# A change to a kernel

A Trainium2 kernel in Tile for eight cores. Each change is traced through the code before it is run; then its result is given, and at the end why.

## The inputs

From the reference program:

~~~python
D_MODEL = 1024
BATCH = 1
SEQ = 1024
DEPTH = 1
GRID_W = 64
CTX_LEN = 256
HEAD_DIM = 64
N_Q_HEADS = 12
N_KV_HEADS = 4
Q_PER_KV = N_Q_HEADS // N_KV_HEADS
ATTN_WIDTH = N_Q_HEADS * HEAD_DIM
KV_WIDTH = N_KV_HEADS * HEAD_DIM
N_FOURIER_GROUPS = 4
FOURIER_GROUP_DIM = 64
FOURIER_WIDTH = N_FOURIER_GROUPS * FOURIER_GROUP_DIM
MIX_WIDTH = FOURIER_WIDTH + ATTN_WIDTH
IN_WIDTH = FOURIER_WIDTH + ATTN_WIDTH + 2 * KV_WIDTH
Q_BLOCK = 128
ROPE_BASE = 10000.0
N_EXPERTS = 16
EC_CAPACITY_FACTOR = 2
D_EXPERT = 2048
N_MOD = 6
NORM_EPS = 1e-6
kernel_name = "hymba_fnet_gqa_ec_moe_dit"
_drawn_inputs = setup_float32
def setup_float32(seed: int = 0) -> dict:
    key = jax.random.key(0)
    ks = jax.random.split(key, 20)
    f32 = jnp.float32
    nrm = lambda k, shp, s: jax.random.normal(k, shp, f32) * s
    return {
        "x": nrm(ks[0], (BATCH, SEQ, D_MODEL), 1.0),
        "c": nrm(ks[1], (BATCH, D_MODEL), 1.0),
        "ctx": nrm(ks[2], (BATCH, CTX_LEN, D_MODEL), 1.0),
        "c_ctx": nrm(ks[3], (D_MODEL,), 1.0),
        "w_mod": nrm(ks[4], (DEPTH, D_MODEL, N_MOD * D_MODEL), 0.5 * D_MODEL ** -0.5),
        "b_mod": nrm(ks[5], (DEPTH, N_MOD * D_MODEL), 0.02),
        "norm_mix_g": 1.0 + nrm(ks[6], (DEPTH, D_MODEL), 0.1),
        "norm_ffn_g": 1.0 + nrm(ks[7], (DEPTH, D_MODEL), 0.1),
        "w_in": nrm(ks[8], (DEPTH, D_MODEL, IN_WIDTH), D_MODEL ** -0.5),
        "w_four": nrm(ks[9], (DEPTH, N_FOURIER_GROUPS, FOURIER_GROUP_DIM, FOURIER_GROUP_DIM), FOURIER_GROUP_DIM ** -0.5),
        "q_norm_g": 1.0 + nrm(ks[10], (DEPTH, HEAD_DIM), 0.1),
        "k_norm_g": 1.0 + nrm(ks[11], (DEPTH, HEAD_DIM), 0.1),
        "w_out": nrm(ks[12], (DEPTH, MIX_WIDTH, D_MODEL), MIX_WIDTH ** -0.5),
        "w_router": nrm(ks[13], (DEPTH, D_MODEL, N_EXPERTS), D_MODEL ** -0.5),
        "w_gate": nrm(ks[14], (DEPTH, N_EXPERTS, D_MODEL, D_EXPERT), D_MODEL ** -0.5),
        "w_up": nrm(ks[15], (DEPTH, N_EXPERTS, D_MODEL, D_EXPERT), D_MODEL ** -0.5),
        "w_down": nrm(ks[16], (DEPTH, N_EXPERTS, D_EXPERT, D_MODEL), D_EXPERT ** -0.5),
        "final_norm_g": 1.0 + nrm(ks[17], (D_MODEL,), 0.1),
    }
def setup_float32(seed=0):
    import zlib
    import numpy as np
    out = dict(_drawn_inputs(seed))
    spreads = {}
    factors = {'ctx': 8.0,
     'c_ctx': 3.504,
     'b_mod': 4.156,
     'norm_mix_g': 4.409,
     'norm_ffn_g': 3.05,
     'q_norm_g': 8.0,
     'k_norm_g': 8.0}
    for name, (base, spread) in spreads.items():
        noise = np.random.default_rng([zlib.crc32(name.encode()), seed]).standard_normal(out[name].shape)
        drawn = base * np.exp(spread * noise) if base else spread * noise
        out[name] = __import__('jax').numpy.asarray(drawn.astype(out[name].dtype))
    for name, factor in factors.items():
        out[name] = (out[name] * factor).astype(out[name].dtype)
    return out
def setup_inputs():
    return {k: jnp.asarray(v).astype(jnp.bfloat16) for k, v in setup_float32(0).items()}
~~~

## The kernel

This version passes the check below. Parts that the changes do not touch are left out, as marked.

~~~python
import numpy as np
import concourse.bass as bass
import concourse.tile as tile
from concourse import mybir
F32, F16, BF, I32 = mybir.dt.float32, mybir.dt.float16, mybir.dt.bfloat16, mybir.dt.int32
ALU = mybir.AluOpType
ACT = mybir.ActivationFunctionType
AX = mybir.AxisListType.X
GROUPS = [list(range(8))]
EPS = 1e-6
ALLAX = ("core_a", "core_b", "hbm")
def input_shard_spec():
    return {
        "c": (None, ALLAX),
        "c_ctx": (ALLAX,),
        "w_mod": (None, ALLAX, None),
        "w_four": (None, ("core_a", "core_b"), None, None),
        "w_gate": (None, ALLAX, None, None),
        "w_up": (None, ALLAX, None, None),
        "w_down": (None, ALLAX, None, None),
    }
def _rope_tables():
# ... lines 23 to 26 left out
    for ax, pos in ((0, t // 64), (1, t % 64)):
        ang = pos[:, None] * fr[None]
        o = 32 * ax
        c[:, o:o + 16] = np.cos(ang)
# ... lines 31 to 34 left out
def _bcast_dram(ap_row, n):
    return ap_row.partition_broadcast(n)
def kernel(tc, ins, outs):
    nc = tc.nc
    out = outs[0]
    V, S, P, T, SP = nc.vector, nc.scalar, nc.gpsimd, nc.tensor, nc.sync
    ident = np.eye(128)
    k = np.arange(128)
    m_, n_ = np.arange(1024)[:, None], np.arange(512)[None, :]
    ang = 2 * np.pi * ((m_ * n_) % 1024) / 1024.0
    ctab = np.concatenate([np.cos(ang) / 32, np.sin(ang) / 32], 1).astype(np.float16)
    a64 = 2 * np.pi * ((np.arange(64)[:, None] * np.arange(64)[None]) % 64) / 64.0
    cs64 = np.concatenate([np.cos(a64) / 8, -np.sin(a64) / 8], 1).astype(np.float16)
    sgn = np.stack([np.ones(128), 1.0 - 2.0 * (k & 1)]).astype(np.float32)[:, :, None]
    tok = 512 * (k[None, :, None] // 64) + 64 * np.arange(8)[:, None, None] + k[None, :, None] % 64
    tix = np.concatenate([np.full((8, 128, 16), -1024), np.broadcast_to(1023 - tok, (8, 128, 16))], 2).astype(np.int32)
    d_id32 = nc.inline_tensor(ident.astype(np.float32), name="c_id32")
    d_id16 = nc.inline_tensor(ident.astype(np.float16), name="c_id16")
    d_iota = nc.inline_tensor(np.tile(k[None], (128, 1)).astype(np.float16), name="c_iota")
# ... lines 54 to 65 left out
    with contextlib.ExitStack() as es:
        es.enter_context(with_ms)
        mp = es.enter_context(tc.tile_pool(name="m", bufs=1))
        tp = es.enter_context(tc.tile_pool(name="tmp", bufs=2))
        pp = es.enter_context(tc.tile_pool(name="ps", bufs=1, space=bass.MemoryType.PSUM))
        K = 1024
        def A(name, shape, dt, off):
            return mp.tile(shape, dt, name=name, offset=off)
        def big(nm):
            return pp.tile([128, 1024], F32, name=nm, tag="big", bufs=2)
        def big16(nm, dt):
            return pp.tile([128, 2048], dt, name=nm, tag="big", bufs=2)
        def sm(nm):
            return pp.tile([128, 512], F32, name=nm, tag="sm", bufs=4)
        def sm16(nm, dt):
            return pp.tile([128, 1024], dt, name=nm, tag="sm", bufs=4)
        cur = [160 * K]
        def PA(name, shape, dt):
            sz = int(np.prod(shape[1:])) * (4 if dt in (F32, I32) else 2)
            o = cur[0]
            cur[0] = o + (sz + 31) // 32 * 32
            return A(name, shape, dt, o)
# ... lines 88 to 106 left out
        _sm = [0]
        def SMC(n):
            o = _sm[0]
            _sm[0] += n
            assert _sm[0] <= 256
            return small[:, o:o + n]
# ... lines 113 to 144 left out
        def after(ld, target):
            tc.add_manual_dep(ld.ins, target.ins.name, mybir.DependencyInfo(mybir.DependencyClass.Sync, mybir.DependencyReason.DATA), reason="order")
# ... lines 147 to 152 left out
        c2 = tp.tile([128, 2], BF, name="c2", tag="c2", bufs=1)
        S.dma_start(c2[:, 0:1], ins["c"][0, :].unsqueeze(1))
        S.dma_start(c2[:, 1:2], ins["c_ctx"][:].unsqueeze(1))
        bm24 = tp.tile([24, 128], BF, name="bm24", tag="bm24", bufs=1)
        S.dma_start(bm24[0:16, :], ins["b_mod"][0, 0:2048].rearrange("(b p) -> b p", p=128))
        S.dma_start(bm24[16:24, :], ins["norm_mix_g"][0, :].rearrange("(b p) -> b p", p=128))
        xin = ins["x"][0]
        qkg = tp.tile([128, 2, 64], BF, name="qkg", tag="qkg", bufs=1)
# ... lines 161 to 170 left out
        P.memset(vf[:, :, 128:129], 1.0)
        eps_t = SMC(2)
        V.memset(eps_t[:, 0:1], EPS)
        V.memset(eps_t[:, 1:2], 64 * EPS)
        ss = SMC(10)
        rstd = SMC(10)
        def x_tile(t):
            pt = sm16(f"pxt{t}", BF)
            for kk in range(8):
                T.transpose(pt[:, 128 * kk:128 * kk + 128], x_sb[:, t, 128 * kk:128 * kk + 128], idbf[:])
            if t == 6:
                fst["pxt6"] = pt
                return
            if t == 0:
                fst['pxt0'] = pt
            else:
                V.tensor_copy(xT[:, :, 128 * t:128 * t + 128], pt[:].rearrange("p (k n) -> p k n", k=8))
        fst = {}
        def x_sq(t):
            junk = tp.tile([128, 1024], BF, name=f"junk{t}", tag="junk", bufs=2)
            S.activation(junk[:], x_sb[:, t, :], ACT.Square, accum_out=ss[:, t:t + 1])
        def x_rstd(a, b):
            S.activation(rstd[:, a:b], ss[:, a:b], ACT.Ln, scale=1.0 / 1024, bias=eps_t[:, 0:1])
            S.activation(rstd[:, a:b], rstd[:, a:b], ACT.Exp, scale=-0.5)
        cs = tp.tile([128, 2], F32, name="cs", tag="cs", bufs=1)
        S.activation(cs[:], c2[:], ACT.Exp, scale=-1.0)
        V.tensor_scalar(cs[:], cs[:], 1.0, None, ALU.add)
        V.reciprocal(cs[:], cs[:])
        V.tensor_tensor(cs[:], cs[:], c2[:], ALU.mult)
        c4 = tp.tile([128, 2, 2], F16, name="c4", tag="c4", bufs=1)
# ... lines 201 to 203 left out
        def warm0(n):
            pz = sm(f"pv{len(wz_)}")
            wz_.append(1)
            for _ in range(n):
                T.matmul(pz[:], idbf[:], wmod[:, 0:512], start=True, stop=True)
# ... lines 209 to 212 left out
        part1 = tp.tile([128, 32], F32, name="part1", tag="part1", bufs=1)
        ipart1 = V.tensor_reduce(part1[:].rearrange("p (b c) -> p b c", c=2), pm[:, 0:64].rearrange("p (b h c) -> p b c h", h=2, c=2), axis=AX, op=ALU.add)
        with tc.collective(replica_groups=GROUPS, shared_outs=[mod1[:]], sems=1, stream=f"s1") as cc:
            inc = cc.remote_dma_broadcast_einops(mod1[:], part1[:], remote_sem=cc.sems[0], repeat="R p f -> S p R f")
            cc.wait_inc(cc.sems[0], inc, acquire=[mod1[:]])
        gq = A("gq", [128, 2, 2, 64], F32, 52224)
        V.tensor_copy(gq[:, 0, 0, :], qkg[:, 0, :])
        V.tensor_scalar(gq[:, 1, 0, :], qkg[:, 1, :], 8.0, None, ALU.mult)
        gv = gq[:].rearrange("p k s (a f j) -> p k s a f j", a=2, f=2)
        for kq in range(2):
# ... lines 223 to 237 left out
        cs64t = tp.tile([64, 128], F16, name="cs64t", tag="cs64t", bufs=1)
        w4 = tp.tile([64, 64], BF, name="w4", tag="w4", bufs=1)
        sg = SMC(1)
        bm40 = tp.tile([40, 128], BF, name="bm40", tag="bm40", bufs=1)
        wrb = tp.tile([128, 8, 16], BF, name="wrb", tag="wrb", bufs=1)
# ... lines 243 to 250 left out
        SP.dma_start(gfin[:], _bcast_dram(ins["final_norm_g"][:], 128))
        Wg = [[None] * 4 for _ in range(2)]
        Wu = [[None] * 4 for _ in range(2)]
        Wd = [[None] * 4 for _ in range(2)]
        def load_gu(e, which, q, off):
            src = ins["w_gate" if which == 0 else "w_up"]
            t = A(f"w{which}_{e}_{q}", [128, 8, 512], BF, off)
            i = SP.dma_start(t[:], src[0, e].rearrange("(k p) f -> p k f", p=128)[:, :, 512 * q:512 * q + 512])
            (Wg if which == 0 else Wu)[e][q] = t
            return i
        def load_d(e, q, off):
            t = A(f"wd_{e}_{q}", [128, 4, 1024], BF, off)
            i = SP.dma_start(t[:], ins["w_down"][0, e].rearrange("(k p) d -> p k d", p=128)[:, 4 * q:4 * q + 4, :])
            Wd[e][q] = t
            return i
# ... lines 266 to 270 left out
        bcol = tp.tile([128, 24], F32, name="bcol", tag="bcol", bufs=1)
        V.tensor_copy(bcol[:], pb[:, 0:24])
        mcol = tp.tile([128, 16, 2], F32, name="mcolm", tag="mcolm", bufs=1)
        V.tensor_reduce(mcol[:], mod1[:].rearrange("p r (b c) -> p b c r", c=2), axis=AX, op=ALU.add)
        V.tensor_tensor(mcol[:], mcol[:], bcol[:, 0:16].unsqueeze(2).broadcast_to([128, 16, 2]), ALU.add)
        acol = tp.tile([128, 8, 2], F32, name="acol", tag="acol", bufs=1)
        V.scalar_tensor_tensor(acol[:], mcol[:, 8:16, :], 1.0, bcol[:, 16:24].unsqueeze(2).broadcast_to([128, 8, 2]), ALU.add, ALU.mult)
        sh4 = tp.tile([128, 8, 2, 2], F16, name="sh4", tag="sh4", bufs=1)
        V.tensor_copy(sh4[:, :, 0, :], mcol[:, 0:8, :])
# ... lines 280 to 283 left out
        for kk in range(8):
            S.activation(whi[:, kk, 0:256], win[:, kk, 0:256], ACT.Copy, scale=acol[:, kk, 0:1])
            V.scalar_tensor_tensor(wlo[:, kk, :], win[:, kk, 0:256], acol[:, kk, 0:1], whi[:, kk, 0:256], ALU.mult, ALU.subtract)
            if kk < 4:
                P.tensor_scalar(whi[:, kk, 256:384], win[:, kk, 256:384], acol[:, kk, 0:1], None, ALU.mult)
        for kk in range(4, 8):
            V.tensor_scalar(whi[:, kk, 256:384], win[:, kk, 256:384], acol[:, kk, 0:1], None, ALU.mult)
        S.copy(xT[:, :, 0:128], fst['pxt0'][:].rearrange('p (k n) -> p k n', k=8))
        S.copy(shw4[:], pw[0:4, 0:384])
# ... lines 293 to 299 left out
        def tabs(i2):
            for tab, s_ in ((tabS, 1), (tabC, 0)):
                P.tensor_tensor(tab[:, 2 * i2:2 * i2 + 2, 3, :], rope[:, 2 * i2:2 * i2 + 2, 64 * s_:64 * s_ + 64], gq[:, 1, s_, :].unsqueeze(1).broadcast_to([128, 2, 64]), ALU.mult)
                for t in range(2 * i2, 2 * i2 + 2):
                    P.tensor_tensor(tab[:, t, 0:3, :], rope[:, t:t + 1, 64 * s_:64 * s_ + 64].broadcast_to([128, 3, 64]), gq[:, 0, s_:s_ + 1, :].broadcast_to([128, 3, 64]), ALU.mult)
        tabs(0)
        win3 = win[:].rearrange("p k (a b) -> p k a b", b=128)
        for kk in range(8):
            P.tensor_scalar(whc[:, kk, :].rearrange("p (a b) -> p a b", a=2), win3[:, kk, 1:3, 64:128], acol[:, kk, 1:2], None, ALU.mult)
        def qkv(t):
            own, ctx = t < 4, t >= 8
# ... lines 311 to 328 left out
        def qev(t, ps):
            own, ctx = t < 4, t >= 8
            rs = rstd[:, t:t + 1]
            if own:
                V.scalar_tensor_tensor(qk[:, t, :], ps[:, 0:256], rs, shw[:, 0:256], ALU.mult, ALU.add)
            elif ctx:
                V.scalar_tensor_tensor(kraw[:, t - 4, :], ps[:, 0:64], rs, shw[:, 384:448], ALU.mult, ALU.add)
                V.scalar_tensor_tensor(vf[:, t, 64:128], ps[:, 64:128], rs, shw[:, 448:512], ALU.mult, ALU.add)
            else:
                V.scalar_tensor_tensor(kraw[:, t - 4, :], ps[:, 192:256], rs, shw[:, 192:256], ALU.mult, ALU.add)
            if not ctx:
                V.scalar_tensor_tensor(vf[:, t, 0:128], ps[:, 256:384], rs, shw[:, 256:384], ALU.mult, ALU.add)
        hss = [tp.tile([128, 8], F32, name=f"hs{i}", tag="hs", bufs=5) for i in range(5)]
        def rope_norm1(i, src, C, S_, n):
            N = 64 * n
# ... lines 344 to 350 left out
            def vw(a):
                return a.rearrange("p (m f j) -> p m f j", f=2, j=16)
# ... lines 353 to 355 left out
        def rope_norm1b(hs, sq, n):
            V.tensor_reduce(hs[:, 0:n], sq.rearrange("p (h d) -> p h d", d=64), axis=AX, op=ALU.add)
            S.activation(hs[:, 0:n], hs[:, 0:n], ACT.Ln, bias=eps_t[:, 1:2])
            S.activation(hs[:, 0:n], hs[:, 0:n], ACT.Exp, scale=-0.5)
        def rope_norm2(i, n):
            N = 64 * n
            co = 128 * max(i - 2, 0)
            hs, t1, t2 = hss[i], t1b[:, i % 2 if i < 2 else 0, co:co + N], t2b[:, co:co + N]
            V.tensor_tensor(t1, t1, t2, ALU.add)
            t13 = t1.rearrange("p (h d) -> p h d", d=64)
            V.tensor_tensor(t13, t13, hs[:, 0:n].unsqueeze(2).broadcast_to([128, n, 64]), ALU.mult)
            return t13
        def fl(ap):
            names = " ".join("abcdef"[:len(ap.shape) - 1])
            return ap.rearrange(f"p {names} -> p ({names})")
        def own1(i):
            return rope_norm1(i, fl(qk[:, 2 * i:2 * i + 2]), fl(tabC[:, 2 * i:2 * i + 2]), fl(tabS[:, 2 * i:2 * i + 2]), 8)
        def own2(i):
            t4 = rope_norm2(i, 8).rearrange("p (t h) d -> p t h d", h=4)
            for u in range(2):
                t = 2 * i + u
                S.copy(rxo[:, t, :, 0:64], t4[:, u])
                P.tensor_copy(rxo[:, t, 3, 65:128], t4[:, u, 3, 0:63])
                P.tensor_tensor(rxo[:, t, 0:3, 65:128], t4[:, u, 0:3, 0:63], rxo[:, t, 0:3, 0:63], ALU.subtract)
        def own3(i):
            pq = big16(f"pq{i}", F16)
            for u in range(2):
                for hd in range(4):
                    T.transpose(pq[:, 256 * hd + 128 * u:256 * hd + 128 * u + 128], rxo[:, 2 * i + u, hd, :], id16[:])
            S.copy(kTo[:, 256 * i:256 * i + 256], pq[:, 768:1024])
            if i:
                own3b(i, pq)
            return pq
        def own3b(i, pq):
            S.copy(qT[:, :, 256 * i:256 * i + 256], pq[:, 0:768].rearrange("p (h n) -> p h n", h=3))
        KG = [(0, 2), (2, 4), (4, 6)]
        def oth1(g):
            a, b = KG[g]
            return rope_norm1(2 + g, fl(kraw[:, a:b]), fl(tabCo[:, a:b]), fl(tabSo[:, a:b]), b - a)
        def oth2(g):
            a, b = KG[g]
            t13 = rope_norm2(2 + g, b - a)
            S.copy(rxk[:, a:b, 0:64], t13)
            P.tensor_copy(rxk[:, a:b, 65:128], t13[:, :, 0:63])
        def oth3(g):
            a, b = KG[g]
            pq = (sm16 if g == 1 else big16)(f"pqo{g}", F16)
            for u in range(a, b):
                T.transpose(pq[:, 128 * (u - a):128 * (u - a) + 128], rxk[:, u, :], id16[:])
            S.copy(kTx[:, 128 * a:128 * b], pq[:, 0:128 * (b - a)])
        def kTs(j):
            return kTo[:, 128 * j:128 * j + 128] if j < 4 else kTx[:, 128 * j - 512:128 * j - 384]
        Mcs = tp.tile([64, 128], F16, name="Mcs", tag="Mcs", bufs=1)
        def fourier_t():
            pM = sm("pM")
            T.matmul(pM[0:64, 0:64], cs64t[:, 0:64], w4[:], start=True, stop=True)
            T.matmul(pM[0:64, 64:128], cs64t[:, 64:128], w4[:], start=True, stop=True)
            pf = sm16("pf", F16)
            for t in range(8):
                T.transpose(pf[0:64, 128 * t:128 * t + 128], vf[:, t, 0:64], id16[:])
            fst["pf"] = pf
            fst["pM"] = pM
        def fourier_c():
            S.copy(Mcs[:], fst["pM"][0:64, 0:128])
            S.copy(fT[:], fst["pf"][0:64, :])
        def fourier_prep2():
            for u in range(2):
                pfc = sm(f"pfc{u}")
                for t in range(4 * u, 4 * u + 4):
                    T.matmul(pfc[:, 128 * (t - 4 * u):128 * (t - 4 * u) + 128], fT[:, 128 * t:128 * t + 128], Mcs[:], start=True, stop=True)
                S.activation(fcs[:, 4 * u:4 * u + 4, :].rearrange("p t n -> p (t n)"), pfc[:], ACT.Copy, scale=sg)
        o_tok = A("o_tok", [128, 4, 256], F16, 100 * K)
        w_out = ins["w_out"][0]
        ct = A("ct", [128, 8, 1024], F16, 16 * K)
        def mod2_mm():
            pm2 = sm("pm2")
            for b in range(32):
                T.matmul(pm2[:, 2 * b:2 * b + 2], wmod[:, 2048 + 128 * b:2176 + 128 * b], c4[:, :, 0], start=True, stop=True)
            fst['pm2'] = pm2
        def mod2_red():
            pm2 = fst['pm2']
            part2 = tp.tile([128, 32], F32, name="part2", tag="part2", bufs=1)
            V.tensor_reduce(part2[:], pm2[:, 0:64].rearrange("p (b h) -> p b h", h=2), axis=AX, op=ALU.add)
            fst["part2"] = part2
        def mod2_ag():
            part2 = fst["part2"]
            with tc.collective(replica_groups=GROUPS, shared_outs=[mod2p[:]], sems=1, stream=f"s2") as cc:
                inc = cc.remote_dma_broadcast_einops(mod2p[:], part2[:], remote_sem=cc.sems[0], repeat="R p f -> S p R f")
                cc.wait_inc(cc.sems[0], inc, acquire=[mod2p[:]])
        mqs = [tp.tile([128, 2, 4], F32, name=f"mq{hd}", tag="mq", bufs=3) for hd in range(3)]
        PTs, pos = {}, {}
        def warm(n):
            pz = sm(f"pz{len(wz_)}")
            wz_.append(1)
            for _ in range(n):
                T.matmul(pz[:], idbf[:], gfin[:, 0:512], start=True, stop=True)
        def q1(t):
            qev(t, qkv(t))
# ... lines 454 to 482 left out
        bcol2 = tp.tile([128, 40], F32, name="bcol2", tag="bcol2", bufs=1)
        V.tensor_copy(bcol2[:], pb2[:, 0:40])
        mcol2 = tp.tile([128, 32], F32, name="mcol2", tag="mcol2", bufs=1)
        imc2 = V.tensor_reduce(mcol2[:], mod2p[:].rearrange("p r b -> p b r"), axis=AX, op=ALU.add)
        V.tensor_tensor(mcol2[:], mcol2[:], bcol2[:, 0:32], ALU.add)
        g1c, sh2c, g2c = mcol2[:, 0:8], mcol2[:, 8:16], mcol2[:, 24:32]
        A2c = SMC(8)
        V.scalar_tensor_tensor(A2c, mcol2[:, 16:24], 1.0, bcol2[:, 32:40], ALU.add, ALU.mult)
        after(SP.dma_start(ct[:], d_ctab[:, :].rearrange("(t p) n -> p t n", p=128)), imc2)
        load_gu(0, 0, 0, 0)
        load_gu(0, 1, 0, 8 * K)
        onesb = tp.tile([128, 2], BF, name="onesb", tag="onesb", bufs=1)
# ... lines 495 to 527 left out
        def max_qt(hd, qt):
            mq = mqs[hd]
            pa = big(f"pa{hd}_{qt}")
            if qt < 4:
# ... lines 532 to 534 left out
                T.matmul(pa[:, 768:1024], qs, kTx[:, 0:256], start=True, stop=True)
                V.tensor_reduce(mq[:, 0, qt:qt + 1], pa[:], axis=AX, op=ALU.max)
            else:
                for u in range(4):
                    T.matmul(pa[:, 256 * u:256 * u + 256], qT[:, hd, 128 * u:128 * u + 128], kTx[:, 256:512], start=True, stop=True)
                V.tensor_reduce(mq[:, 1, :], pa[:].rearrange("p (q n) -> p q n", q=4), axis=AX, op=ALU.max)
        mns = [tp.tile([128, 4], F16, name=f"mn{hd}", tag="mn", bufs=3) for hd in range(3)]
        def max_fin1(hd):
            V.tensor_reduce(mns[hd][:], mqs[hd][:].rearrange("p a q -> p q a"), axis=AX, op=ALU.max, negate=True)
        def max_fin2(hd):
            pmr = sm(f"pmr{hd}")
            for qt in range(4):
                T.matmul(pmr[64:65, 128 * qt:128 * qt + 128], mns[hd][:, qt:qt + 1], id16[:], start=True, stop=True)
            S.copy(qT[64:65, hd, :], pmr[64:65, :])
        def st_tile(hd, j):
            if j == 0:
                PTs[hd] = A(f"PT{hd}", [128, 10, 512], F16, 64 * K + 10 * K * (hd % 2))
            pS = sm(f"pS{hd}_{j}")
            T.matmul(pS[:], kTs(j), qT[:, hd, :], start=True, stop=True)
            S.activation(PTs[hd][:, j, :], pS[:], ACT.Exp)
        def pv(hd, half):
            po = sm(f"po{hd}_{half}")
            for u in range(2):
                qt = 2 * half + u
                for kt in range(10):
                    T.matmul(po[:, 65 * u:65 * u + 65], PTs[hd][:, kt, 128 * qt:128 * qt + 128], vf[:, kt, 64:129], start=kt == 0, stop=kt == 9)
            return hd, 2 * half, 2, po
        def pv2(kts):
            if 0 in kts:
                pos[2] = big("po2")
            for kt in kts:
                for qt in range(4):
                    T.matmul(pos[2][:, 65 * qt:65 * qt + 65], PTs[2][:, kt, 128 * qt:128 * qt + 128], vf[:, kt, 64:129], start=kt == 0 and qt == 0, stop=kt == 9, skip_group_check=True)
        def evict(hd, q0, n, po):
            po4 = po[:, 0:65 * n].rearrange("p (q n) -> p q n", n=65)
            rc = tp.tile([128, 4, 1], F32, name=f"rc{hd}_{q0}", tag="rc", bufs=2)
            V.reciprocal(rc[:, 0:n], po4[:, :, 64:65])
            V.tensor_tensor(o_tok[:, q0:q0 + n, 64 * hd:64 * hd + 64], po4[:, :, 0:64], rc[:, 0:n].broadcast_to([128, n, 64]), ALU.mult)
        def fourier(bs):
            if 0 in bs:
                fst["py"] = sm("py")
            py = fst["py"]
            for b in bs:
                for a in range(8):
                    for u in range(2):
                        T.matmul(py[:, 64 * b:64 * b + 64], ct[:, a, 512 * u + 128 * b:512 * u + 128 * b + 128], fcs[:, a, 64 * u:64 * u + 64], start=(a == 0 and u == 0), stop=(a == 7 and u == 1))
        def fourier_ev():
            S.activation(o_tok[:, :, 192:256], fst["py"][:, 0:256].rearrange("p (b n) -> p b n", b=4), ACT.Copy, scale=sg)
        exs = [A(f"ex{c}", [128, 8, 64], F16, 120 * K + 1024 * c) for c in range(2)]
        mixT = [A(f"mixT{c}", [128, 8, 64], F16, 122 * K + 1024 * c) for c in range(2)]
        def send_o(c):
            ex, mx = exs[c], mixT[c]
            px = (sm16, big16)[c](f"px{c}", F16)
            for qt in range(4):
                T.transpose(px[:, 128 * qt:128 * qt + 128], o_tok[:, qt, 128 * c:128 * c + 128], id16[:])
            V.tensor_copy(ex[:].rearrange("p s j -> p (s j)"), px[:, 0:512])
            with tc.collective(replica_groups=GROUPS, shared_outs=[mx[:]], sems=1, stream=f"o{c}") as cc:
                inc = cc.remote_dma_broadcast_einops(mx[:], ex[:], remote_sem=cc.sems[0], rearrange="R p S j -> S p R j")
                cc.wait_inc(cc.sems[0], inc, acquire=[mx[:]])
        ob_ = {}
        def outproj(c, ds=range(8)):
            if c == 0 and 0 in ds:
                ob_["pO"] = [sm(f"pO{u}") for u in range(4)]
            for d in ds:
                for g in range(4):
                    ob_["i"] = T.matmul(ob_["pO"][d // 2][:, 128 * (d % 2):128 * (d % 2) + 128], wo[:, 2 * g + c, 128 * d:128 * d + 128], mixT[c][:, 2 * g:2 * g + 2, :].rearrange("p r j -> p (r j)"), start=(c == 0 and g == 0 and d % 2 == 0), stop=(c == 1 and g == 3), skip_group_check=True)
        def load_wo():
            wqv = w_out[256:1024, :].rearrange("(g r) d -> r g d", r=192)
            wo4 = wo[:].rearrange("p (g c) d -> p g c d", c=2)
            SP.dma_start(wo4[:, :, 0, :], wqv[0:128])
            SP.dma_start(wo4[0:64, :, 1, :], wqv[128:192])
            SP.dma_start(wo4[64:128, :, 1, :], w_out[0:256, :].rearrange("(g r) d -> r g d", r=64))
        def load_w0(q):
            load_gu(0, 0, q, 16 * K * q)
            load_gu(0, 1, q, 16 * K * q + 8 * K)
# ... lines 610 to 664 left out
        wr = tp.tile([128, 8, 16], F32, name="wr", tag="wr", bufs=1)
        wA = tp.tile([128, 8, 16], F32, name="wA", tag="wA", bufs=1)
# ... lines 667 to 669 left out
        P.tensor_copy(wr[:], wrb[:])
        P.tensor_tensor(wA[:], wr[:], A2c.unsqueeze(2).broadcast_to([128, 8, 16]), ALU.mult)
        st_tile(1, 8)
        max_fin2(2)
# ... lines 674 to 686 left out
        T.matmul(psw2[:, 0:16], one1[:], shr[:], start=True, stop=True)
        shwr = SMC(16)
        S.copy(shwr, psw2[:, 0:16])
        st_tile(2, 3)
# ... lines 691 to 714 left out
        def mix(d):
            V.scalar_tensor_tensor(x1T[:, d, :], ob_["pO"][d // 2][:, 128 * (d % 2):128 * (d % 2) + 128], g1c[:, d:d + 1], xoT[:, d, :], ALU.mult, ALU.add)
            S.activation(sqT[:, d, :], x1T[:, d, :], ACT.Square)
        def route(d):
            T.matmul(pL[:, 0:16], x1T[:, d, :], wA[:, d, :], start=d == 0, stop=d == 7)
        def sumsq(d):
            T.matmul(pQ[:, 0:1], sqT[:, d, :], onesb[:, 0:1], start=d == 0, stop=d == 7)
# ... lines 722 to 727 left out
        outproj(1, (6,))
        sumsq(1)
        route(1)
        outproj(1, (7,))
        mix(6)
        mix(7)
        route(2)
        sumsq(2)
        route(3)
        sumsq(3)
        route(4)
        sumsq(4)
        sumsq(5)
        route(5)
        sumsq(6)
        sumsq(7)
        s2 = SMC(1)
        S.activation(s2, pQ[:, 0:1], ACT.Ln, scale=1.0 / 1024, bias=eps_t[:, 0:1])
        route(6)
        route(7)
        px1h = [sm("px1a"), sm("px1b")]
        for d in range(8):
            T.transpose(px1h[d // 4][:, 128 * (d % 4):128 * (d % 4) + 128], x1T[:, d, :], id32[:])
        S.activation(s2, s2, ACT.Exp, scale=-0.5)
        lm = SMC(2)
        lg = SMC(16)
        V.scalar_tensor_tensor(lg, pL[:, 0:16], s2, shwr, ALU.mult, ALU.add)
        aff = tp.tile([128, 8, 4], F32, name="aff", tag="aff", bufs=1)
        V.tensor_reduce(lm[:, 0:1], lg, axis=AX, op=ALU.max, negate=True)
        S.activation(lg, lg, ACT.Exp, bias=lm[:, 0:1], accum_out=lm[:, 1:2])
        S.activation(xnb[:], px1h[1][:], ACT.Copy, scale=s2)
        V.reciprocal(lm[:, 1:2], lm[:, 1:2])
        lg3 = lg.rearrange("p (s f) -> p s f", f=2)
        P.tensor_scalar(aff[:, :, 2:4], lg3, lm[:, 1:2], None, ALU.mult)
        kf = SMC(16)
        V.tensor_scalar(kf, lg, lm[:, 1:2], 1e-30, ALU.mult, ALU.max)
        ki = kf.bitcast(I32)
        V.tensor_tensor(ki, ki, tixt[:, 0:16], ALU.bitwise_and)
        V.tensor_tensor(aff[:, :, 0:2].bitcast(I32), ki.rearrange("p (s f) -> p s f", f=2), tixt[:, 16:32].rearrange("p (s f) -> p s f", f=2), ALU.bitwise_or)
        V.tensor_scalar(xna[:], px1h[0][:], s2, None, ALU.mult)
        with tc.collective(replica_groups=GROUPS, shared_outs=[affo[:]], sems=1, stream=f"s4") as cc:
            inc = cc.remote_dma_broadcast_einops(affo[:], aff[:], remote_sem=cc.sems[0], rearrange="R p S f -> S p R f")
            cc.wait_inc(cc.sems[0], inc, acquire=[affo[:]])
        for u in range(2):
            S.copy(x1[:, 512 * u:512 * u + 512], px1h[u][:])
        for u in range(2):
            hv = h2all[:, :, 512 * u:512 * u + 512]
            with tc.collective(replica_groups=GROUPS, shared_outs=[hv], sems=1, stream=f"s5{u}") as cch:
                inch = cch.remote_dma_broadcast_einops(hv, (xna, xnb)[u][:], remote_sem=cch.sems[0], repeat="R p f -> S p R f")
                cch.wait_inc(cch.sems[0], inch, acquire=[hv])
        pzr = sm("pzr")
        for _ in range(3):
            T.matmul(pzr[:], idbf[:], gfin[:, 0:512], start=True, stop=True)
        oneh = A("oneh", [128, 8, 2, 128], BF, 156 * K)
        iaff = V.tensor_copy(rnk[:, 0, :].unsqueeze(2), affo[:, :, 0:1])
        aff2 = tp.tile([128, 8, 2, 2], BF, name="aff2", tag="aff2", bufs=1)
        gat = SMC(2)
        rsum = SMC(18)
        kc = SMC(8)
        kc0 = SMC(5)
        P.memset(kc0[:, 0:2], 192.0)
        P.memset(kc0[:, 2:5], 128.0)
        cmpi = {}
        for b in range(8):
            P.memset(kc[:, b:b + 1], 1023.0 - 128 * b)
        def rank_rows(e):
            if e == 0:
                pBh = [sm("pB0a"), sm("pB0b")]
            else:
                pB = big(f"pB{e}")
            for r in range(8):
                T.transpose(pBh[r // 4][:, 128 * (r % 4):128 * (r % 4) + 128] if e == 0 else pB[:, 128 * r:128 * r + 128], affo[:, r, e:e + 1].broadcast_to([128, 128]), id32[:])
            rowb = A(f"rowb{e}", [128, 1024], F32, (148 + 4 * e) * K)
            if e == 0:
                S.copy(rowb[:, 0:512], pBh[0][:])
                V.tensor_copy(rowb[:, 512:1024], pBh[1][:])
            else:
                S.copy(rowb[:], pB[:])
            return rowb
        def rank_cmp(e, rowb, ts=range(8)):
            Ms = {}
            for t in ts:
                M = A(f"M{e}_{t}", [128, 1024], BF, (128 + 2 * t if t < 5 else 132 + 2 * t) * K)
                if e == 0 and t < 3:
                    w_ = 1024 if t < 2 else 640
                    if t == 2:
                        V.tensor_scalar(M[:, 640:1024], rowb[:, 640:1024], affo[:, t, e:e + 1], 0.0, ALU.is_lt, ALU.add, accum_out=rsum[:, 16:17])
                    S.activation(M[:, 128 * t:w_], rowb[:, 128 * t:w_], ACT.Sign, scale=-1.0, bias=affo[:, t, e:e + 1], accum_out=rsum[:, t:t + 1])
                elif e == 0:
                    cmpi[t] = V.tensor_scalar(M[:, 384:1024], rowb[:, 384:1024], affo[:, t, e:e + 1], None, ALU.is_lt)
                else:
                    V.tensor_scalar(M[:, 128 * t:1024], rowb[:, 128 * t:1024], affo[:, t, e:e + 1], 0.0, ALU.is_lt, ALU.add, accum_out=rsum[:, 8 + t:9 + t])
                Ms[t] = M
            if e == 0:
                V.tensor_scalar(rsum[:, 16:17], rsum[:, 16:17], -1.0, 192.0, ALU.mult, ALU.add)
                V.tensor_scalar(rnk[:, 0, 0:3], rsum[:, 0:3], -0.5, 511.5, ALU.mult, ALU.add)
                V.tensor_tensor(rnk[:, 0, 2:3], rnk[:, 0, 2:3], rsum[:, 16:17], ALU.add)
            else:
                V.tensor_tensor(rnk[:, 1, :], kc, rsum[:, 8:16], ALU.subtract)
            return Ms
        def rank_cnt(e, Ms):
            pk = sm(f"pk{e}")
            if e == 0:
                pz0 = sm("pz0_")
            mms = [(t, i) for t in ([3, 0, 4, 5, 6, 1, 7, 2] if e == 0 else range(8)) for i in (range(max(t + 1, 1) if t < 3 or e else 3, 8))]
            prev = None
            for n, (t, i) in enumerate(mms):
                if e == 0 and t != prev and t in (3, 0, 4, 5, 6):
                    T.matmul(pz0[:], idbf[:], gfin[:, 0:512], start=True, stop=True)
                prev = t
                T.matmul(pk[:, i:i + 1], Ms[t][:, 128 * i:128 * i + 128], onesb[:, 1:2] if e == 0 and (t < 2 or t == 2 and i < 5) else onesb[:, 0:1], start=n == 0, stop=n == len(mms) - 1, skip_group_check=True)
            if e == 0:
                for n in range(3):
                    T.matmul(pz0[:], idbf[:], gfin[:, 0:512], start=True, stop=True)
                V.tensor_tensor(rnk[:, 0, 3:8], pk[:, 3:8], kc0, ALU.add)
                V.tensor_tensor(rnk[:, 0, 1:3], pk[:, 1:3], rnk[:, 0, 1:3], ALU.add)
            else:
                V.tensor_tensor(rnk[:, 1, 1:8], pk[:, 1:8], rnk[:, 1, 1:8], ALU.add)
            for t in range(8):
                V.tensor_scalar(oneh[:, t, e, :], iota[:], rnk[:, e, t:t + 1], None, ALU.is_equal)
        def dispatch(e):
            pDs = [sm(f"pD{e}_{hf}") for hf in range(2)]
            for t in range(8):
                for dd in range(4):
                    d = dd % 2
                    T.matmul(pDs[dd // 2][:, 128 * d:128 * d + 128], h2all[:, t, 128 * dd:128 * dd + 128], oneh[:, t, e, :], start=t == 0 and d == 0, stop=t == 7, skip_group_check=True)
            for hf in range(4):
                if hf < 2:
                    pD = pDs[hf]
                else:
                    pD = sm(f"pD{e}_{hf}")
                    for d in range(2):
                        for t in range(8):
                            dd = 2 * hf + d
                            T.matmul(pD[:, 128 * d:128 * d + 128], h2all[:, t, 128 * dd:128 * dd + 128], oneh[:, t, e, :], start=t == 0, stop=t == 7)
                for d in range(2):
                    dd = 2 * hf + d
                    if d:
                        S.activation(xeT[:, dd, 128 * e:128 * e + 128], pD[:, 128 * d:128 * d + 128], ACT.Identity, scale=A2c[:, dd:dd + 1], bias=sh2c[:, dd:dd + 1])
                    else:
                        V.tensor_scalar(xeT[:, dd, 128 * e:128 * e + 128], pD[:, 128 * d:128 * d + 128], A2c[:, dd:dd + 1], sh2c[:, dd:dd + 1], ALU.mult, ALU.add)
        def finish_route(e):
            pgt = sm(f"pgt{e}")
            for t in range(8):
                T.matmul(pgt[:, 0:2], oneh[:, t, e, :], aff2[:, t, :, e], start=t == 0, stop=t == 7)
            V.tensor_reduce(gat[:, e:e + 1], pgt[:, 0:2], axis=AX, op=ALU.add)
            pg = sm16(f"poh{e}", BF)
            for t in range(8):
                T.transpose(pg[:, 128 * t:128 * t + 128], oneh[:, t, e, :], idbf[:])
            V.tensor_copy(ohT[:, e, :], pg[:])
        hidT = [None, None]
        def gate_up(e, q):
            if q == 0:
                hidT[e] = hid0 if e == 0 else A("hidT1", [128, 16, 128], BF, h2o)
            pG = sm(f"pG{e}_{q}")
            pU = big(f"pU{e}_{q}")
            for f in range(4):
                for kk in range(8):
                    T.matmul(pG[:, 128 * f:128 * f + 128], Wg[e][q][:, kk, 128 * f:128 * f + 128], xeT[:, kk, 128 * e:128 * e + 128], start=kk == 0, stop=kk == 7)
            for f in range(4):
                for kk in range(8):
                    T.matmul(pU[:, 128 * f:128 * f + 128], Wu[e][q][:, kk, 128 * f:128 * f + 128], xeT[:, kk, 128 * e:128 * e + 128], start=kk == 0, stop=kk == 7)
            sg_t = tp.tile([128, 512], F32, name=f"sg{e}_{q}", tag="junk", bufs=2)
            S.activation(sg_t[:], pG[:], ACT.Silu)
            V.tensor_tensor(hidT[e][:, 4 * q:4 * q + 4, :].rearrange("p f s -> p (f s)"), sg_t[:], pU[:, 0:512], ALU.mult)
        rb0 = rank_rows(0)
        M0 = rank_cmp(0, rb0)
        for q in range(4):
            if q:
                load_gu(1, 0, q, 64 * K + 16 * K * q)
            i1 = load_gu(1, 1, q, 64 * K + 16 * K * q + 8 * K)
            if q == 0:
                after(i1, cmpi[7])
        g2r = A("g2r", [128, 1024], F16, xoff)
        pg2 = [sm(f"pg2{u}") for u in range(2)]
        rb1 = rank_rows(1)
        for kk in range(8):
            T.transpose(pg2[kk // 4][:, 128 * (kk % 4):128 * (kk % 4) + 128], g2c[:, kk:kk + 1].broadcast_to([128, 128]), id32[:])
        for u in range(2):
            S.copy(g2r[:, 512 * u:512 * u + 512], pg2[u][:])
        rank_cnt(0, M0)
        V.tensor_copy(aff2[:, :, 0, :], affo[:, :, 2:4])
        V.tensor_tensor(aff2[:, :, 1, :], affo[:, :, 2:4], aff2[:, :, 0, :], ALU.subtract)
        dispatch(0)
        M1 = rank_cmp(1, rb1)
        gate_up(0, 0)
        gate_up(0, 1)
        rank_cnt(1, M1)
        gate_up(0, 2)
        dispatch(1)
        gate_up(0, 3)
        for q in range(4):
            load_d(0, q, 128 * K + 8 * K * q)
        for e in range(2):
            finish_route(e)
        for q in range(4):
            load_d(1, q, 8 * K * q)
        for q in range(4):
            gate_up(1, q)
        ye = A("ye", [128, 2, 1024], BF, 64 * K)
        zall = A("zall", [128, 8, 1024], BF, 68 * K)
        rall = A("rall", [128, 8], F32, 86 * K)
        x2 = A("x2", [128, 1024], F32, 88 * K)
        zm = A("zm", [128, 1024], BF, 92 * K)
        oall = A("oall", [128, 8, 1024], BF, 96 * K)
        CH = [(0, 256), (256, 256), (512, 256), (768, 128), (896, 128)]
        fs = SMC(6)
        nh_ = SMC(1)
        P.memset(nh_, -0.5)
        rcv = {}
        def down(ci, es=(0, 1)):
            o, w = CH[ci]
            for e in es:
                pY = sm(f"pY{ci}_{e}")
                for f in range(16):
                    T.matmul(pY[:, 0:w], hidT[e][:, f, :], Wd[e][f // 4][:, f % 4, o:o + w], start=f == 0, stop=f == 15)
                S.activation(ye[:, e, o:o + w], pY[:, 0:w], ACT.Copy, scale=gat[:, e:e + 1])
        def combine(ci, act=False):
            o, w = CH[ci]
            po_ = 32 * K + o * 16
            part = A(f"part{ci}", [128, 8, w], BF, po_)
            recv = A(f"recv{ci}", [128, 8, w], BF, po_ + 16 * K)
            n = 512 // w
            for r0 in range(0, 8, n):
                pC = sm(f"pC{ci}_{r0}")
                for r in range(r0, r0 + n):
                    for e in range(2):
                        T.matmul(pC[:, w * (r - r0):w * (r - r0) + w], ohT[:, e, 128 * r:128 * r + 128], ye[:, e, o:o + w], start=e == 0, stop=e == 1)
                (S.copy if act or (r0 // n) % 2 else V.tensor_copy)(part[:, r0:r0 + n, :].rearrange("p r w -> p (r w)"), pC[:, 0:n * w])
            with tc.collective(replica_groups=GROUPS, shared_outs=[recv[:]], sems=1, stream=f"r{ci}") as cc:
                inc = cc.remote_dma_broadcast_einops(recv[:], part[:], remote_sem=cc.sems[0], rearrange="R p S f -> S p R f")
                cc.wait_inc(cc.sems[0], inc, acquire=[recv[:]])
            rcv[ci] = recv
        def square(ci):
            o, w = CH[ci]
            junk = tp.tile([128, 512], BF, name=f"junkC{ci}", tag="junk", bufs=2)
            S.activation(junk[:, 0:w], x2[:, o:o + w], ACT.Square, accum_out=fs[:, ci:ci + 1])
        ysum = {}
        def settle_sum(ci):
            o, w = CH[ci]
            if ci < 2:
                acc4 = A(f"acc4{ci}", [128, 4, 256], F32, 112 * K)
                rc_ = rcv[ci]
                V.tensor_tensor(acc4[:], rc_[:, 0:4, :], rc_[:, 4:8, :], ALU.add)
                V.tensor_tensor(acc4[:, 0:2], acc4[:, 0:2], acc4[:, 2:4], ALU.add)
                V.tensor_tensor(acc4[:, 0], acc4[:, 0], acc4[:, 1], ALU.add)
                ysum[ci] = acc4[:, 0, :]
            else:
                pA = big(f"pA{ci}")
                for r in range(8):
                    T.matmul(pA[:, 0:w], idbf[:], rcv[ci][:, r, :], start=r == 0, stop=r == 7)
                ysum[ci] = pA[:, 0:w]
        def settle_post(ci):
            o, w = CH[ci]
            V.tensor_tensor(x2[:, o:o + w], ysum[ci], g2r[:, o:o + w], ALU.mult)
            V.tensor_tensor(x2[:, o:o + w], x2[:, o:o + w], x1[:, o:o + w], ALU.add)
            V.tensor_tensor(zm[:, o:o + w], x2[:, o:o + w], gfin[:, o:o + w], ALU.mult)
            square(ci)
        def settle(ci):
            settle_sum(ci)
            settle_post(ci)
        def send_z(o, wz):
            with tc.collective(replica_groups=GROUPS, shared_outs=[zall[:, :, o:o + wz]], sems=1, stream=f"z{o}") as cc:
                inc = cc.remote_dma_broadcast_einops(zall[:, :, o:o + wz], zm[:, o:o + wz], remote_sem=cc.sems[0], repeat="R p f -> S p R f")
                cc.wait_inc(cc.sems[0], inc, acquire=[zall[:, :, o:o + wz]])
        down(0)
        down(1, (0,))
        combine(0)
        down(1, (1,))
        down(2, (0,))
        combine(1, act=True)
        settle(0)
        send_z(0, 256)
        down(2, (1,))
        down(3, (0,))
        combine(2, act=True)
        settle_sum(1)
        down(3, (1,))
        down(4, (0,))
        settle_post(1)
        send_z(256, 256)
        combine(3)
        down(4, (1,))
        settle_sum(2)
        combine(4)
        settle_post(2)
        send_z(512, 256)
        settle(3)
        settle(4)
        send_z(768, 256)
        V.tensor_reduce(fs[:, 5:6], fs[:, 0:5], axis=AX, op=ALU.add)
        V.tensor_scalar(fs[:, 5:6], fs[:, 5:6], 1.0 / 1024, EPS, ALU.mult, ALU.add)
        P.tensor_tensor(fs[:, 5:6], fs[:, 5:6], nh_, ALU.pow)
        with tc.collective(replica_groups=GROUPS, shared_outs=[rall[:]], sems=1, stream="rst") as cc:
            inc = cc.remote_dma_broadcast_einops(rall[:].unsqueeze(2), fs[:, 5:6], remote_sem=cc.sems[0], repeat="R p f -> S p R f")
            cc.wait_inc(cc.sems[0], inc, acquire=[rall[:]])
        for r in range(8):
            V.tensor_scalar(oall[:, r, :], zall[:, r, :], rall[:, r:r + 1], None, ALU.mult)
            if r < 2:
                SP.dma_start(out[0, 64 * r:64 * (r + 1), :], oall[0:64, r, :])
            if r % 2:
                for h_ in ((0, 1) if r > 1 else (1,)):
                    SP.dma_start(out[0, 512 * h_ + 64 * (r - 1):512 * h_ + 64 * (r + 1), :].rearrange("(r j) d -> j r d", j=64), oall[64 * h_:64 * h_ + 64, r - 1:r + 1, :])
~~~

## The check

Each version is built for the chip and then run in the instruction-level simulator with its race detector on. The run must end, and the outputs must be finite and agree with the reference within bounds. A version can fail by a data race, a semaphore race, a deadlock, NaN or inf, wrong values, a read of memory that it has not written, or a refusal by the build. The simulator fills memory that was never written with NaN and refuses most reads of bytes that still belong to an earlier tile. Tile gives a tile its slot at its first write; tiles of one tag take their slots in the order in which the code first writes them, while other ready work may be reordered; a deadlock over slots is found when the kernel is built. The race detector takes semaphore waits and drains, with what follows from them, as order. Queue order serves between TensorE's matmuls and transposes, except in the row-tile case below; on another engine it does not order a compute instruction's write after an earlier compute instruction's read, whatever the distance. It also counts as data races, when nothing orders them, two engines on one PSUM bank and 32-partition quadrant, reads included; two matmuls from different row tiles of one tiling mode into one bank and quadrant; and two Pool instructions in which different Q7 cores both read or both write the same 16 partitions, the cores being counted from each operand's start partition. A wait on an engine's compute instruction covers its earlier compute instructions. Most reads of SBUF or PSUM bytes last written under another tensor's name are refused, padding included.

## Change 1, to the kernel above

~~~diff
--- before.py
+++ after.py
@@ -925,15 +925,13 @@
         for q in range(4):
             gate_up(1, q)
         ye = A("ye", [128, 2, 1024], BF, 64 * K)
-        zall = A("zall", [128, 8, 1024], BF, 68 * K)
+        zall = A("zall", [128, 8, 1026], BF, 68 * K)
         rall = A("rall", [128, 8], F32, 86 * K)
         x2 = A("x2", [128, 1024], F32, 88 * K)
-        zm = A("zm", [128, 1024], BF, 92 * K)
+        zm = A("zm", [128, 1026], BF, 92 * K)
         oall = A("oall", [128, 8, 1024], BF, 96 * K)
         CH = [(0, 256), (256, 256), (512, 256), (768, 128), (896, 128)]
         fs = SMC(6)
-        nh_ = SMC(1)
-        P.memset(nh_, -0.5)
         rcv = {}
         def down(ci, es=(0, 1)):
             o, w = CH[ci]
@@ -1014,15 +1012,13 @@
         send_z(512, 256)
         settle(3)
         settle(4)
-        send_z(768, 256)
-        V.tensor_reduce(fs[:, 5:6], fs[:, 0:5], axis=AX, op=ALU.add)
-        V.tensor_scalar(fs[:, 5:6], fs[:, 5:6], 1.0 / 1024, EPS, ALU.mult, ALU.add)
-        P.tensor_tensor(fs[:, 5:6], fs[:, 5:6], nh_, ALU.pow)
-        with tc.collective(replica_groups=GROUPS, shared_outs=[rall[:]], sems=1, stream="rst") as cc:
-            inc = cc.remote_dma_broadcast_einops(rall[:].unsqueeze(2), fs[:, 5:6], remote_sem=cc.sems[0], repeat="R p f -> S p R f")
-            cc.wait_inc(cc.sems[0], inc, acquire=[rall[:]])
+        V.tensor_reduce(zm[:, 1024:1026].bitcast(F32), fs[:, 0:5], axis=AX, op=ALU.add)
+        send_z(768, 258)
+        S.activation(fs[:, 5:6], eps_t[:, 0:1], ACT.Ln)
+        S.activation(rall[:].unsqueeze(2), zall[:, :, 1024:1026].bitcast(F32), ACT.Ln, scale=1.0 / 1024, bias=eps_t[:, 0:1])
+        S.activation(rall[:], rall[:], ACT.Exp, scale=-0.5)
         for r in range(8):
-            V.tensor_scalar(oall[:, r, :], zall[:, r, :], rall[:, r:r + 1], None, ALU.mult)
+            V.tensor_scalar(oall[:, r, :], zall[:, r, 0:1024], rall[:, r:r + 1], None, ALU.mult)
             if r < 2:
                 SP.dma_start(out[0, 64 * r:64 * (r + 1), :], oall[0:64, r, :])
             if r % 2:
~~~

### Trace

1. The diff in order.
- `zall` grows from [128, 8, 1024] to [128, 8, 1026] BF at 68K. The row pitch goes from 2048 to 2052 bytes.
- `zm` grows from 1024 to 1026 BF columns at 92K.
- `nh_ = SMC(1)` and its `P.memset` go.
- After `settle(4)`, a `tensor_reduce` puts the sum of `fs[:, 0:5]` into `zm[:, 1024:1026].bitcast(F32)`.
- `send_z(768, 256)` becomes `send_z(768, 258)`, issued after the reduce.
- The `tensor_scalar`, the Pool `pow` and the collective on stream "rst" go. Three ScalarE activations replace them: a Ln into `fs[:, 5:6]`, a Ln from `zall` into `rall`, and an Exp in place on `rall`.
- The final scaling reads `zall[:, r, 0:1024]`.
- No PSUM bank or pool tag changes.

2. Does the larger `zall` reach its neighbour? Its size is 8 × 1026 × 2 = 16416 bytes, which is already a multiple of 32. It starts at 69632 and ends at 86048. `rall` starts at 86K = 88064, so 2016 bytes remain. `zm` starts at 94208, takes 2052 bytes (2080 padded) and ends by 96288. `oall` starts at 98304. `x2` spans 88K to 92K and ends where `zm` begins. None of these tiles overlaps another.

3. Which earlier tiles own the added bytes? `load_gu(1, 0, q, 64 * K + 16 * K * q)` with q=1 puts a gate weight at 80K to 88K, and the matching up weight is at 88K to 96K. The bytes 84K to 84K+32 were therefore part of the gate weight that old `zall` already overlapped between 80K and 84K. Likewise the tail of `zm` at 94K lies in the up weight it overlapped before. Both weights are last read by `gate_up(1, 1)`, ahead of `down(0)` and of any write to `zall` or `zm`. The larger tiles wait on the releases of the same weights as the smaller ones, so no new cycle over space appears. `rall` at 86K also lies in the gate weight. Its first writer is now a local activation, still later than `gate_up(1, 1)`.

4. Are the operands of the new reduce legal? `zm[:, 1024:1026]` is 4 bytes per partition at byte 2048, and 94208 + 2048 is divisible by 4. The row of 1026 elements is an even count, so the FP32 view has a row of 513 words. The bitcast turns shape [128, 2] into [128, 1], which matches a reduce of [128, 5] along X. The output dtype is F32, so nothing accumulates in bf16. The destination is SBUF, so the PSUM narrow-write rule is not involved.

5. Are all five inputs of that reduce ready? `square(ci)` writes `fs[:, ci:ci + 1]` through `accum_out`. The calls are settle(0), settle_post(1), settle_post(2), settle(3) and settle(4), covering 0 to 4. They run on ScalarE while the reduce is on VectorE. The tile dependency gives the semaphore wait, as it did for the old reduce with the same input.

6. What does each send move, and is it written?
- `send_z(0, 256)`: columns 0 to 255, written by settle(0).
- `send_z(256, 256)`: written by `settle_post(1)`.
- `send_z(512, 256)`: 512 to 767, by `settle_post(2)`.
- `send_z(768, 258)`: columns 768 to 1025. settle(3) writes 768 to 895, settle(4) writes 896 to 1023, and the reduce writes 1024 and 1025.

All 258 columns have a writer before the send in code. The reduce writes columns that no earlier send reads, so it makes no write-after-read hazard with the send of 512 to 767. The four `zall` destinations are disjoint in columns within each row.

7. Could the wider send tear or misplace the sum? Source slice [128, 258] and destination slice [128, 8, 258] agree in f = 258. For r=0 the sum lands at byte 2048, for r=3 at 3 × 2052 + 2048 = 8204, and for r=7 at 14364 + 2048 = 16412, ending at 16416, exactly the tile's end. The dtype is BF on both sides, so no cast occurs and the four bytes of each FP32 pass unchanged. `cc.wait_inc` acquires `zall[:, :, 768:1026]`, so the reader of 1024:1026 is behind arrival from all cores. The skill's SDMA page ("DMA: Bandwidth & Descriptors") says of a DMA's own semaphore that only the full completion increment means that the data has landed; what is waited for here is the full `inc` on `cc.sems[0]`, the arrivals from all cores.

8. Can the low half of the FP32 look like a bf16 NaN? Yes: sixteen mantissa bits can form exponent 255. It would matter only if something computed on those elements as bf16. The DMA is a plain copy, and the scaling reads `zall[:, r, 0:1024]`, which excludes them. The only arithmetic read is the FP32 view. A finite check on a copied bf16 view would be builder or simulator behaviour that no printed line shows. It stays as a residual doubt, not a fault.

9. Is the first Ln harmless? It reads `eps_t[:, 0:1]` = 1e-6, set by `V.memset`, and gives about -13.8, finite. It writes `fs[:, 5:6]`, which nobody reads now. The reduce touches `fs[:, 0:5]` only, so no byte is shared. Its bias is left at default, as in earlier Exp calls. If the scheduler moves it, no value depends on it.

10. Is the second Ln right? Input `zall[:, :, 1024:1026].bitcast(F32)` is [128, 8, 1] with a step of 513 words. The base is 69632 + 2048, a multiple of 4, and so is 2052. Output `rall[:].unsqueeze(2)` is [128, 8, 1]. Scale is 1/1024 and the bias is a [128, 1] pointer, giving ln(sum/1024 + 1e-6). Exp with scale -0.5 gives (mean + eps)^-0.5, the same quantity as the old `pow`. The arguments are ordinary positive mean squares. Same-engine read-after-write does need a wait on this engine; both instructions use the tile `rall`, so the dependency tracking supplies it. The table sets hold Ln and Exp, and the compiler places the loads. The errors measured for Exp are far below bf16 output rounding.

11. Does index r still mean the same core? "R p f -> S p R f" puts the sender in the R axis for both data and sum, so `rall[:, r]` scales row r with that core's statistic. Partition p is the token in both. The scaling waits across ScalarE to VectorE on `rall`, and each `zall[:, r, 0:1024]` start is 2052 r, element aligned.

12. What waited on the removed pieces? The "rst" semaphore had only its own `wait_inc`, and its only product was `rall`. The name `nh_` was used only by `pow`. `_sm` shrinks by one, so the assert of 256 holds. Later SMC slices do not exist.

13. Weighing. The riskiest new access is the FP32 read of `zall[:, :, 1024:1026]`. It is closed by the reduce into `zm[:, 1024:1026]` ahead of the send, and by the acquire over `zall[:, :, o:o + wz]` with o + wz = 1026. The remaining doubt is the halves seen as bf16 in flight. The expectation is that the version passes.

Verdict before the run: it passes the check (chance of passing: 84 in 100).

### Result

The version produced NaN or inf.

~~~text
concourse.bass_interp.WorkerFailure: Worker process crashed during simulation: 6 (exit code 1), 8 (exit code 1)
Worker 6 raised bass_rust.NonfiniteError: zm_2438 has 2 nan elements, 0.006056201550387597%
(The other workers' errors are in this exception's `raised`, and on stderr.)
~~~

## Trying a fix

Step 8 names it: 2 NaN elements at 0.006056201550387597% make 33024 = 128 × 258, the slice `send_z(768, 258)` sends as BF, where low halves of the FP32 sum can read as NaN. A repair must send finite BF values; splitting the sum keeps one send.

~~~diff
--- before.py
+++ after.py
@@ -1013,8 +1013,11 @@
         settle(3)
         settle(4)
-        V.tensor_reduce(zm[:, 1024:1026].bitcast(F32), fs[:, 0:5], axis=AX, op=ALU.add)
+        V.tensor_reduce(fs[:, 5:6], fs[:, 0:5], axis=AX, op=ALU.add)
+        V.tensor_copy(zm[:, 1024:1025], fs[:, 5:6])
+        V.tensor_tensor(zm[:, 1025:1026], fs[:, 5:6], zm[:, 1024:1025], ALU.subtract)
         send_z(768, 258)
         S.activation(fs[:, 5:6], eps_t[:, 0:1], ACT.Ln)
-        S.activation(rall[:].unsqueeze(2), zall[:, :, 1024:1026].bitcast(F32), ACT.Ln, scale=1.0 / 1024, bias=eps_t[:, 0:1])
+        V.tensor_reduce(rall[:], zall[:, :, 1024:1026], axis=AX, op=ALU.add)
+        S.activation(rall[:], rall[:], ACT.Ln, scale=1.0 / 1024, bias=eps_t[:, 0:1])
         S.activation(rall[:], rall[:], ACT.Exp, scale=-0.5)
         for r in range(8):
~~~

Both added columns now hold true BF numbers: the rounded sum and its remainder, as `aff2` already splits a value. Their FP32 sum keeps about sixteen bits, ample for a BF output. The first Ln overwrites `fs[:, 5:6]`, so it must follow the VectorE reads, which Tile orders. No space or semaphore is added. What remains is a fault hidden behind the stop, such as the odd row pitch or the values. Chance of passing: 91 in 100.

The patched version passed the check.

The run confirms that the NaN came from the sum's raw halves; the patched version was not run on a chip. The patch cures the fault and keeps one send. It gives up the sum's lowest bits, adds VectorE work on both sides of the send, and ties the first Ln to reads of `fs[:, 5:6]`. "A repair must send finite BF values" is too strong: the operand has to be finite in the dtype under which it is sent.

## Why change 1 failed

The rule is inferred from the message, whose percentage fits the 128 × 258 BF elements of the send's source: the simulator tests that source in the dtype of its access pattern, although the send is a plain copy. Before the change every BF send here carried true BF values, and the statistic travelled from an F32 tile to an F32 tile. On a chip the default DMA operation is a memory copy, per the Trainium skill's DMA page, so the bits would arrive intact and only the checker objects (not run).

The trace in hindsight. Step 8 reached the place and let it go. Its sentence that a NaN half "would matter only if something computed on those elements as bf16" is false under this check, which stopped the run although nothing computes on them as bf16. The step named a finite check on the copied bf16 view and set it aside because no printed line shows one, though NaN or inf is among the failures that the check lists. The chance could have been counted. In 254 of 65536 patterns the low half is a NaN, and 8 × 128 = 1024 sums are sent. If the low bits are taken as evenly spread, about 4 NaNs are expected over the eight cores, and no NaN anywhere has a chance near 2 %. The doubt was close to certain once the send is checked.

Step 7 said that the four bytes "pass unchanged" because "no cast occurs". That holds for the transport, but it does not address how the operand is judged. Step 13 then repeated the doubt and still forecast a pass. The space sums of step 2 and the column coverage of step 6 hold, and the patched version rests on both.

To carry over. When a change puts raw bits of one type, such as FP32 words, into a tile of another float type through a bitcast, check every instruction or send that reads those bytes under the tile's dtype, plain copies included, and count how many elements are likely to read as NaN or inf.
